# A change to a kernel

A Trainium2 kernel in raw Bass. Each change is traced through the code before it is run; then its result is given, and at the end why.

## The inputs

From the reference program:

~~~python
D_MODEL = 1024
BATCH = 1
SEQ = 256
DEPTH = 2
HEAD_DIM = 64
SB_HEADS = (3 * D_MODEL) // (8 * HEAD_DIM)
FOX_HEADS = (3 * D_MODEL) // (8 * HEAD_DIM)
SB_DIM = SB_HEADS * HEAD_DIM
FOX_DIM = FOX_HEADS * HEAD_DIM
POOL_WINDOWS = (2, 4, 8, 16)
POOL_DIM = D_MODEL // 4
POOL_GROUP = POOL_DIM // len(POOL_WINDOWS)
MIX_DIM = SB_DIM + FOX_DIM + POOL_DIM
SPLIT_POINTS = [SB_DIM, 2 * SB_DIM, 3 * SB_DIM,
                3 * SB_DIM + FOX_DIM, 3 * SB_DIM + 2 * FOX_DIM, 3 * SB_DIM + 3 * FOX_DIM,
                3 * SB_DIM + 3 * FOX_DIM + FOX_HEADS]
C_IN = 3 * SB_DIM + 3 * FOX_DIM + FOX_HEADS + POOL_DIM
Q_BLOCK = 128
MEM_LEN = 256
XA_HEADS = 4
XA_HEAD_DIM = D_MODEL // XA_HEADS
D_FF = ((8 * D_MODEL // 3 + 255) // 256) * 256
N_EXPERTS = 8
TOP_K = 2
MOE_BLOCK = 256
N_DENSE = (DEPTH + 1) // 2
N_MOE = DEPTH // 2
EPS = 1e-6
kernel_name = 'hymba_sb_fox_pool_moe_trunk'
_drawn_inputs = setup_inputs
def setup_inputs(seed: int = 0) -> dict:
    key = jax.random.key(seed)
    ks = jax.random.split(key, 26)
    f32 = jnp.float32
    def nrm(k, shape, fan_in):
        return jax.random.normal(k, shape, f32) * (fan_in ** -0.5)
    def gain(k, shape):
        return 1.0 + 0.05 * jax.random.normal(k, shape, f32)
    return {
        'x': jax.random.normal(ks[0], (BATCH, SEQ, D_MODEL), f32),
        'mem': jax.random.normal(ks[1], (BATCH, MEM_LEN, D_MODEL), f32),
        'mix_norm_pre': gain(ks[2], (DEPTH, D_MODEL)),
        'mix_norm_post': gain(ks[3], (DEPTH, D_MODEL)),
        'w_in': nrm(ks[4], (DEPTH, D_MODEL, C_IN), D_MODEL),
        'b_forget': 2.0 + 0.5 * jax.random.normal(ks[5], (DEPTH, FOX_HEADS), f32),
        'pool_w': nrm(ks[6], (DEPTH, len(POOL_WINDOWS), POOL_GROUP, POOL_GROUP), POOL_GROUP),
        'pool_scale': 1.0 + 0.1 * jax.random.normal(ks[7], (DEPTH, POOL_DIM), f32),
        'w_out': nrm(ks[8], (DEPTH, MIX_DIM, D_MODEL), MIX_DIM),
        'xa_norm_pre': gain(ks[9], (DEPTH, D_MODEL)),
        'xa_norm_post': gain(ks[10], (DEPTH, D_MODEL)),
        'mem_norm': gain(ks[11], (DEPTH, D_MODEL)),
        'xa_wq': nrm(ks[12], (DEPTH, D_MODEL, D_MODEL), D_MODEL),
        'xa_wkv': nrm(ks[13], (DEPTH, D_MODEL, 2 * D_MODEL), D_MODEL),
        'xa_wo': nrm(ks[14], (DEPTH, D_MODEL, D_MODEL), D_MODEL),
        'ffn_norm_pre': gain(ks[15], (DEPTH, D_MODEL)),
        'ffn_norm_post': gain(ks[16], (DEPTH, D_MODEL)),
        'dense_w_gate': nrm(ks[17], (N_DENSE, D_MODEL, D_FF), D_MODEL),
        'dense_w_up': nrm(ks[18], (N_DENSE, D_MODEL, D_FF), D_MODEL),
        'dense_w_down': nrm(ks[19], (N_DENSE, D_FF, D_MODEL), D_FF),
        'router_w': nrm(ks[20], (N_MOE, D_MODEL, N_EXPERTS), D_MODEL),
        'moe_w_gate': nrm(ks[21], (N_MOE, N_EXPERTS, D_MODEL, D_FF), D_MODEL),
        'moe_w_up': nrm(ks[22], (N_MOE, N_EXPERTS, D_MODEL, D_FF), D_MODEL),
        'moe_w_down': nrm(ks[23], (N_MOE, N_EXPERTS, D_FF, D_MODEL), D_FF),
    }
def setup_inputs(seed=0):
    import zlib
    import numpy as np
    out = dict(_drawn_inputs(seed))
    spreads = {}
    factors = {}
    for name, (base, spread) in spreads.items():
        noise = np.random.default_rng([zlib.crc32(name.encode()), seed]).standard_normal(out[name].shape)
        drawn = base * np.exp(spread * noise) if base else spread * noise
        out[name] = __import__('jax').numpy.asarray(drawn.astype(out[name].dtype))
    for name, factor in factors.items():
        out[name] = (out[name] * factor).astype(out[name].dtype)
    return out
~~~

## The kernel

This version passes the check below. Parts that the changes do not touch are left out, as marked.

~~~python
from contextlib import ExitStack, nullcontext
import numpy as np
import concourse.bass as bass
from concourse import mybir
ALU = mybir.AluOpType
ACT = mybir.ActivationFunctionType
AX_X = mybir.AxisListType.X
F32 = mybir.dt.float32
F32R = mybir.dt.float32r
I32 = mybir.dt.int32
U32 = mybir.dt.uint32
P = 128
D = 1024
SEQ = 256
DEPTH = 2
KT = D // P
# ... lines 17 to 31 left out
HALF = 512
BANKS = 8
# ... lines 34 to 45 left out
HALVES = 4
HALF_PIECE = PIECE // 2
WIDE = 2 * FFC
WIDE_STEPS = 6
GROUPS = 4
UNITS = ((1, 0, 6), (0, 0, 3), (3, 0, 6), (0, 3, 6), (2, 0, 6), (6, 0, 6), (5, 0, 3), (4, 0, 6), (5, 3, 6), (7, 0, 6))
COUNT_UNITS = len(UNITS)
# ... lines 53 to 91 left out
C_MOE = (DEPTH - 1) * (PIECES + MIXER) + PIECES
TOTAL = C_MOE + MIXER * EXPERTS
def of_step(s):
    return 2 if s < WIDE_STEPS - 1 else 1
def in_stream():
    order = []
    for u, (_, start, stop) in enumerate(UNITS):
# ... lines 99 to 105 left out
STREAM = in_stream()
PLACE_OF = {what: C_MOE + n for n, what in enumerate(STREAM)}
PIECES_BEFORE = [sum(what[0] < u for what in STREAM) for u in range(COUNT_UNITS + 1)]
assert len(STREAM) == MIXER * EXPERTS
def piece(u, kind, s, i=0):
    return PLACE_OF[u, kind, s, i]
# ... lines 112 to 115 left out
def rows_at(u, s, where):
    _, start, stop = UNITS[u]
# ... lines 118 to 134 left out
        at = slice(n * FFC, (n + 1) * FFC)
# ... lines 136 to 172 left out
def build(nc, a, out, consts_dram):
    with ExitStack() as ctx:
        def sb(name, shape, dt=F32):
            return ctx.enter_context(nc.sbuf_tensor(name, shape, dt))
        def sem(name):
            return ctx.enter_context(nc.semaphore(name))
        banks = ctx.enter_context(nc.psum_tensor("banks", [P, BANKS, HALF], F32))
# ... lines 180 to 216 left out
        with ExitStack() as as_parts:
            share_parts = as_parts.enter_context(nc.sbuf_tensor("share_parts", [P, 4096], F32R))
        after_heads = sb("after_heads", [P, 4096])
        with ExitStack() as as_low:
            rows_low = as_low.enter_context(nc.sbuf_tensor("rows_low", [P, 2, KT, SEQ], F32R))
        token_rows = sb("token_rows", [P, 2, KT, SEQ])
        rows_high = sb("rows_high", [P, KT, P], F32R)
        piece_high = sb("piece_high", [P, HALVES, HALF_PIECE], F32R)
# ... lines 225 to 271 left out
        y_high = view(share_parts, 0, 2, D)
# ... lines 273 to 315 left out
        gate_slot = view(small, 204, 2)
# ... lines 317 to 348 left out
        fox_scored, fox_masked, fox_exp, fox_prob, fox_turned, fox_pt, fox_out, fox_high, fox_mix = (
            sem(f"fox_{n}") for n in ("scored", "masked", "exp", "prob", "turned", "pt", "out", "high", "mix"))
        sb_scored, sb_soft, sb_kept, sb_summed, sb_logw, sb_wt, sb_out, sb_high, sb_mix = (
            sem(f"sb_{n}") for n in ("scored", "soft", "kept", "summed", "logw", "wt", "out", "high", "mix"))
        xa_scored, xa_max, xa_exp, xa_prob, xa_turned, xa_pt, xa_out, xa_high, xa_mix = (
            sem(f"xa_{n}") for n in ("scored", "max", "exp", "prob", "turned", "pt", "out", "high", "mix"))
# ... lines 355 to 365 left out
        rest_done, half_done = sem("rest_done"), sem("half_done")
        half_high, half_low = sem("half_high"), sem("half_low")
        rows_high_ready, rows_low_ready = sem("rows_high_ready"), sem("rows_low_ready")
# ... lines 369 to 374 stand in the diff
        chosen_ready = sem("chosen_ready")
        rank_full, rank_ready = sem("rank_full"), sem("rank_ready")
        place_ready, place_rows_ready = sem("place_ready"), sem("place_rows_ready")
        gathered, x_ready = sem("gathered"), sem("x_ready")
        spread_full, spread_ready = sem("spread_full"), sem("spread_ready")
        sum_full, sum_added = sem("sum_full"), sem("sum_added")
# ... lines 381 to 385 left out
        def wait_moved(eng, n):
            for who, moved in enumerate((tile_act, tile_dve)):
# ... lines 388 to 390 left out
        def highs_before(n):
            names = [None] + DEPTH * [name for name, _ in ORDER]
# ... lines 393 to 415 left out
        def split_tile(layer, stage, i):
            src = banks[:, tile(layer, stage, i) % BANKS, :]
            if stage == "pool":
                g, d = G_POOL + 2 * layer + i, 2 * PAIRS + i
                return [(mix_high[:, d, :], src[:, 0:SEQ], gcols[:, g:g + 1], mix_low[:, d, :])]
            parts = []
            for j in range(2):
                d = 2 * i + j
                g = GAIN_OF[stage] + KT * layer + d
                high, low = (mix_high, mix_low) if stage == "xaT" else (x_high, x_low)
                parts.append((high[:, d, :], src[:, j * SEQ:(j + 1) * SEQ], gcols[:, g:g + 1], low[:, d, :]))
            return parts
        def plain_tile(move, layer, stage, i):
            src = banks[:, tile(layer, stage, i) % BANKS, 0:SEQ]
            cols = slice(i // 2 * FFC, (i // 2 + 1) * FFC)
            if stage == "f":
                return move(forget[0:HEADS, 0, :], src[0:HEADS, :])
            if stage == "u":
                return move(u_pad[:, i, PAD:], src)
            if stage == "fqk":
                for h in (2 * (i % PAIRS), 2 * (i % PAIRS) + 1):
                    ins = move((fox_q if i < PAIRS else fox_k)[own_rows(h), h, :], src[own_rows(h), :],
                               HD ** -0.5 if i < PAIRS else 1.0)
                return ins
            if stage == "sqk":
                return move(qkT[:, 2 * PAIRS + i, :], src, HD ** -0.5 if i < PAIRS else 1.0)
            if stage == "xk":
                return move(xkT[:, i, :], src)
            if stage == "xq":
                return move(xqT[:, i, :], src, XHD ** -0.5)
# ... lines 446 to 449 left out
            return move(dst[:, i % 2, cols], src)
        c_moe = C_MOE
        def width(s):
            return of_step(s) * FFC
        def blocks_per_step(s):
            return width(s) // P
        def wait_mixed(eng, c):
            eng.wait_ge(mixed, MIXER + (c - c_moe + 1))
# ... lines 458 to 463 left out
        def turned_of(s):
            return view(banks[:, 7, :], 0, GROUPS, P)[:, 0:2 * of_step(s), :]
        def turned_wide(s):
            both = banks[:, 4:6, :].rearrange("p a b -> p (a b)")
            return view(both, 0, GROUPS, SEQ)[:, 0:2 * of_step(s), :]
        def halves_at(e, s):
            at = 2 if is_last(e, s) else 0
            return range(at, at + of_step(s))
        def columns_at(e, s):
            return slice(P, 2 * P) if is_last(e, s) else slice(0, P)
        def rows_bank(groups):
            return 7 if groups < GROUPS else 6
        def count_of(eng, e):
            return eng.value_load(count_i[0:1, UNITS[e][0]:UNITS[e][0] + 1], min_val=0, max_val=SEQ)
        def experts(eng, name, do):
            for e in range(COUNT_UNITS):
# ... lines 480 to 486 left out
                else:
                    eng.br_cond(tokens < MOST[here - 1] + 1, f"{name}_under{here}_{e}", f"{name}_at{here}_{e}")
                    with nc.body(f"{name}_at{here}_{e}", valid_engines=[eng.engine]):
                        eng.br_cond(tokens < MOST[here] + 1, f"{name}_class{here}_{e}", f"{name}_over{here}_{e}")
                with nc.body(f"{name}_class{here}_{e}", valid_engines=[eng.engine]):
# ... lines 492 to 494 left out
        def other_classes(eng, name, do):
            for e in range(COUNT_UNITS):
                tokens, here, before = counts[name][e], STRAIGHT.get(e, 1), chosen_in[name][e]
                def choose(label, classes):
                    with nc.body(f"{name}_{label}_{e}", parent=before, valid_engines=[eng.engine]):
                        if len(classes) == 1:
                            eng.br(f"{name}_class{classes[0]}_{e}")
                            return
                        rest = "_".join(str(groups) for groups in classes[1:])
                        eng.br_cond(tokens < MOST[classes[0]] + 1, f"{name}_class{classes[0]}_{e}", f"{name}_of{rest}_{e}")
                    choose(f"of{rest}", classes[1:])
                if here > 0:
                    choose(f"under{here}", list(range(0, here)))
                choose(f"over{here}", list(range(here + 1, GROUPS + 1)))
                for groups in range(0, GROUPS + 1):
                    if groups != here:
                        with nc.body(f"{name}_class{groups}_{e}", parent=before, valid_engines=[eng.engine]):
# ... lines 512 to 517 left out
        def decay_rows(h, at):
            first_row = HD - HD * (h % 2) + at
            return slice(first_row, first_row + HEADS)
        def head_bank(layer, b):
# ... lines 522 to 534 stand in the diff
            if groups == 3:
                return banks[:, 6, 3 * P + block:3 * P + block + 1]
            return banks[:, 7, SEQ + block:SEQ + block + 1]
        more_from = c_moe + RAW
# ... lines 539 to 549 left out
        def half_number(c, half):
            return 2 * (c - c_moe) + half
        def halves(e, kind, s):
            return [(piece(e, kind, s, i), half) for i in range(of_step(s)) for half in range(2)]
# ... lines 554 to 561 stand in the diff
            return raw_at(c)[:, half * HALF_PIECE:(half + 1) * HALF_PIECE]
        h_last = view(raw_at(TOTAL), 0, TT, D)
        gpost_last = raw_at(TOTAL + 1)[:, 0:D]
# ... lines 565 to 573 left out
        def _(sp):
# ... lines 575 to 590 left out
            def load(c, r=0, n=None):
# ... lines 592 to 599 left out
                elif RAW <= c < more_from:
                    sp.wait_ge(low_ready, r * RAW + (c - RAW + 1))
                src = a["pieces"][bass.ds(n + c, 1), :, :].rearrange("o p n -> p (o n)") if n is not None else a["pieces"][c]
                sp.dma_start(raw_at(c), src).then_inc(raw_in[slot(c)], 16)
# ... lines 604 to 635 left out
        def _(pool):
# ... lines 637 to 652 left out
            for layer in range(DEPTH):
# ... lines 654 to 666 left out
                for c in range(2):
                    u = u_pad[:, c, :]
                    end = PAD + SEQ
                    def wider(dst, src, shift):
                        lo = 2 * shift - 1
                        chain(pool.tensor_tensor(dst[:, lo:end], src[:, lo:end], src[:, lo - shift:end - shift], ALU.add))
# ... lines 673 to 677 left out
                    for half, src in enumerate((run_a, run_b)):
                        rows = slice(64 * half, 64 * half + 64)
                        chain(pool.tensor_tensor(pool_r[rows, c, :], src[rows, PAD:end], inv_count[rows, c, :], ALU.mult))
# ... lines 681 to 694 left out
            def places_of_rows(e):
                n = UNITS[e][0]
                pool.wait_ge(spread_full, e)
                for t in range(TT):
# ... lines 699 to 702 left out
                    for i, again in enumerate(rank_again):
# ... lines 704 to 719 left out
        def _(act):
# ... lines 721 to 725 left out
            def move(out_, in_, scale=1.0):
                return act.activation(out_, in_, ACT.Copy, scale=scale)
# ... lines 728 to 761 left out
            def take(layer, stage, i):
                n = tile(layer, stage, i)
                if splits(layer, stage):
                    act.wait_ge(tile_full, n + 1)
                    for dst, src, gain, _ in split_tile(layer, stage, i):
                        ins = move(dst, src, gain)
                    ins.then_inc(tile_high, 1)
                elif stage in NORMED:
                    act.wait_ge(tile_full, n + 1)
                    rms_part(norm(layer, 2 * NORMED.index(stage) + 1), i % 2, i // 2, 4, banks[:, n % BANKS, 0:FFC])
                elif MOVER[n] == 0:
# ... lines 773 to 801 left out
            def head_front(layer, i):
# ... lines 803 to 809 left out
                for t, cols in enumerate((slice(0, P), slice(P, TRI))):
# ... lines 811 to 898 left out
            def expert(e, groups):
                blocks, bank = blocks_of(groups), rows_bank(groups)
                def take_silu(s):
                    wait_mixed(act, piece(e, "gate", s, of_step(s) - 1))
# ... lines 903 to 905 left out
                    elif groups == 1:
                        ins = act.activation(inner[s % 2][:, 0:width(s) // 2], banks[:, 4, 0:width(s) // 2], ACT.Silu)
                    elif groups < GROUPS:
# ... lines 909 to 912 left out
                def take_spread(at):
                    act.wait_ge(spread_full, e + 1)
                    for block in range(blocks):
                        move(gate_slot[:, block:block + 1], gate_column(groups, block))
                    move(spread[:, 0:blocks, :].rearrange("p a b -> p (a b)"),
                         banks[:, at, 0:blocks * SEQ]).then_inc(spread_ready, 1)
                start, stop = UNITS[e][1:]
                last = stop - 1
                def next_rows(s, where):
                    what = rows_at(e, s, where)
                    if what == "spread":
                        take_spread(5 if groups == 3 and where == "mid" else bank)
                    elif what is not None:
                        take_rows(e + 1, what, bank)
# ... lines 927 to 941 stand in the diff
                        else:
                            act.wait_ge(half_done, c - 2 - c_moe + 1)
                    if half == 0:
# ... lines 945 to 949 left out
                def take_last_turned():
                    act.wait_ge(hidden_turned, step_at(e, last) + 1)
                    if of_step(last) == 2:
                        move(turned_parts[:, 0, 0:2, :], turned_of(last)[:, 0:2, :]).then_inc(first_high, 1)
                    else:
                        move(turned_parts[:, 0, 0:2, :], turned_of(last)).then_inc(turned_high, 1)
                        act.nop().then_inc(first_high, 1)
                def take_rest_turned():
                    act.wait_ge(first_turned, e + 1)
                    wait_mixed(act, piece(e, "down", last - 1, 1))
                    move(turned_parts[:, 0, 2:4, :], turned_of(last)[:, 2:4, :]).then_inc(turned_high, 1)
                def split_expert():
# ... lines 962 to 969 left out
                    for s in range(start, stop):
                        ups = halves(e, "up", s)
                        downs = halves(e, "down", s - 1) if s > start else []
# ... lines 973 to 987 left out
                        next_rows(s, "out")
                    take_last_turned()
                    next_rows(last, "mid")
# ... lines 991 to 996 stand in the diff
                        make_high(c, half)
                    take_output()
                if groups == 3:
                    return split_expert()
                act.nop().then_inc(rest_silu, stop - start)
                act.nop().then_inc(turned_high, stop - start)
# ... lines 1003 to 1008 stand in the diff
                        next_rows(s, where)
                take_output()
            act.preload_act_table_set("natural_log_exp_and_others")
            act.dma_start(gcols[:, :], a["gains"]).then_inc(vectors_in, 16)
            for layer in range(DEPTH):
                pre(layer, 0)
                if layer == 0:
                    split(0, 0)
                    act.wait_ge(vectors_in, 16)
                    act.nop().then_inc(tile_act, 1)
# ... lines 1019 to 1095 left out
        def _(dve):
# ... lines 1097 to 1104 left out
            def normed(n, t, dst, src):
                return dve.tensor_scalar(dst[:, t, :], src[:, t, :], inv_rms(n, t), None, ALU.mult)
# ... lines 1107 to 1109 left out
            def give_gain(dst, src, at, post=gpost):
                return dve.tensor_tensor(dst, src, post[:, at], ALU.mult)
# ... lines 1112 to 1114 left out
            def move(out_, in_, scale=1.0):
                return dve.tensor_scalar(out_, in_, scale, None, ALU.mult)
            def low(out_, in_, high, gain=None):
                if gain is None:
                    return dve.tensor_tensor(out_, in_, plain(high), ALU.subtract)
                return dve.scalar_tensor_tensor(out=out_, in0=in_, scalar=gain, in1=plain(high), op0=ALU.mult,
                                                op1=ALU.subtract)
            def split(layer, c, r=0):
                dve.wait_ge(high_ready, r * RAW + (c + 1))
                low(low_at(c), raw_at(c), high_at(c)).then_inc(low_ready, 1)
            def take(layer, stage, i):
                n = tile(layer, stage, i)
                if splits(layer, stage):
                    dve.wait_ge(tile_high, highs_before(n) + 1)
                    for high, src, gain, dst in split_tile(layer, stage, i):
                        ins = low(dst, src, high, gain)
                    ins.then_inc(tile_dve, 1)
                elif stage in NORMED:
# ... lines 1133 to 1140 left out
                elif MOVER[n] == 1:
# ... lines 1142 to 1173 left out
            def head_front(layer, i):
# ... lines 1175 to 1178 left out
                for t, cols in enumerate((slice(0, P), slice(P, TRI))):
# ... lines 1180 to 1190 left out
                for t, cols in enumerate((slice(0, P), slice(P, TRI))):
# ... lines 1192 to 1194 left out
            def heads(layer):
                for i in range(1, HEADS + 2):
# ... lines 1197 to 1205 left out
                    if i >= 2 and i % 2 == 1:
                        pair = (i - 3) // 2
                        dve.wait_ge(sb_high, PAIRS * layer + pair + 1)
                        low(mix_low[:, pair, :], head_bank(layer, 7)[:, 0:SEQ], mix_high[:, pair, :]).then_inc(sb_mix, 1)
                        dve.wait_ge(fox_high, PAIRS * layer + pair + 1)
                        low(mix_low[:, PAIRS + pair, :], head_bank(layer, 6)[:, 0:SEQ],
# ... lines 1212 to 1225 left out
            def xa_heads(layer):
                for i in range(2, XH + 2):
# ... lines 1228 to 1232 left out
                    low(mix_low[:, both, :].rearrange("p a b -> p (a b)"), cross_bank(layer, 4 + j % 2),
# ... lines 1234 to 1241 left out
            def take_hidden(n, last=False):
                dve.wait_ge(hT_half, n + 1)
                high, dst = hT_last if last else (hT_high, hT_low)
                low(dst, hidden, high).then_inc(hT_ready, 1)
# ... lines 1246 to 1261 left out
            def take_output(layer, c):
                dve.wait_ge(gpost_in, 16 * (3 * layer + 3))
                before = parts_before(layer, "y")
                for t in range(TT):
# ... lines 1266 to 1269 left out
                    for hh in (1, 0):
                        at = slice(hh * HALF, (hh + 1) * HALF)
# ... lines 1272 to 1289 left out
            def add_share(e, i):
                t, hh = i // 2, i % 2
                dve.wait_ge(sum_full, e * 4 + (i + 1))
                dst = res[:, t, hh * HALF:(hh + 1) * HALF]
# ... lines 1294 to 1297 left out
            def expert(e, groups):
                blocks = blocks_of(groups)
                def multiply(s):
                    dve.wait_ge(silu_ready, step_at(e, s) + 1)
                    wait_mixed(dve, piece(e, "up", s, of_step(s) - 1))
# ... lines 1303 to 1305 left out
                    elif groups == 1:
                        some, up = inner[s % 2][:, 0:width(s) // 2], banks[:, 5, 0:width(s) // 2]
                    elif groups < GROUPS:
# ... lines 1309 to 1312 left out
                def take_turned(s):
# ... lines 1314 to 1317 left out
                    elif groups == 1:
                        parts = halves_at(e, s)
                        ins = move(turned[:, parts[0]:parts[-1] + 1, 0:P], turned_of(s)[:, 0:len(parts), :])
                    elif groups == 2:
                        ins = move(turned[:, 0:2 * of_step(s), columns_at(e, s)], turned_of(s))
                    elif groups == 3:
                        dve.wait_ge(turned_high, step_of(e, s) + 1)
                        some = slice(0, blocks_per_step(s))
                        ins = low(turned_parts[:, 1, some, :], turned_of(s), turned_parts[:, 0, some, :])
                    else:
                        ins = move(turned[:, 0:2 * of_step(s), :], turned_wide(s))
                    ins.then_inc(hT_ready, 1)
# ... lines 1330 to 1338 stand in the diff
                            add_share(e - 1, i)
                def take_last_turned():
                    if of_step(last) == 2:
                        dve.wait_ge(first_high, e + 1)
                        low(turned_parts[:, 1, 0:2, :], turned_of(last)[:, 0:2, :],
                            turned_parts[:, 0, 0:2, :]).then_inc(first_turned, 1)
                    else:
                        take_turned(last)
                        dve.nop().then_inc(first_turned, 1)
                def take_rest_turned():
                    dve.wait_ge(turned_high, step_of(e, last) + 1)
                    low(turned_parts[:, 1, 2:4, :], turned_of(last)[:, 2:4, :], turned_parts[:, 0, 2:4, :]).then_inc(hT_ready, 1)
                def multiply_rest(s):
                    dve.wait_ge(rest_silu, step_of(e, s) + 1)
                    used = slice(0, QUARTER * blocks_per_step(s))
                    rest = inner_rest[s % 2][used, :]
                    dve.tensor_tensor(rest, rest, banks[used, 6, P:2 * P], ALU.mult).then_inc(rest_hidden, 1)
# ... lines 1356 to 1359 left out
                def make_low(c, half):
                    dve.wait_ge(half_high, half_number(c, half) + 1)
                    if half == 0:
                        dve.wait_ge(rest_done, c - c_moe + 1)
                    low(low_half(c, half), raw_half(c, half), high_half(c, half)).then_inc(half_low, 1)
                def split_expert():
                    dve.wait_ge(rows_high_ready, e + 1)
                    low(rows_low[:, e % 2, :, 0:P], token_rows[:, e % 2, :, 0:P], rows_high[:, :, :]).then_inc(rows_low_ready, 1)
                    for c, half in halves(e, "gate", start):
                        make_low(c, half)
                    for s in range(start, stop):
                        ups = halves(e, "up", s)
                        downs = halves(e, "down", s - 1) if s > start else []
# ... lines 1373 to 1377 left out
                        else:
                            add_shares((0, 1))
# ... lines 1380 to 1386 left out
                        else:
                            add_shares((2, 3))
                        if s < last:
                            for c, half in halves(e, "gate", s + 1):
                                make_low(c, half)
                    take_last_turned()
# ... lines 1393 to 1398 stand in the diff
                        make_low(c, half)
                    take_output()
                if groups == 3:
                    return split_expert()
                dve.nop().then_inc(rest_hidden, stop - start)
                dve.nop().then_inc(rest_ready, stop - start)
# ... lines 1405 to 1418 stand in the diff
                    take_turned(last)
                take_output()
            def make_row(t):
                dve.scalar_tensor_tensor(out=xn[:, t, :], in0=h_res[:, t, :], scalar=inv_rms(norm(DEPTH - 1, 4), t), in1=gpre,
                                         op0=ALU.mult, op1=ALU.mult).then_inc(row_gained, 1)
            def low_rows(pair):
                at = slice(pair * SEQ, (pair + 1) * SEQ)
                dve.wait_ge(row_high, TT)
                low(xn_low[:, :, at], xn[:, :, at], xn_high[:, :, at]).then_inc(row_low, 1)
            def route():
# ... lines 1429 to 1452 left out
                low_rows(0)
# ... lines 1454 to 1457 left out
                for pair in range(1, ROW_PAIRS):
                    low_rows(pair)
# ... lines 1460 to 1489 left out
            for layer in range(DEPTH):
# ... lines 1491 to 1498 left out
                low(f_low, w_forget[:, layer, :, :], f_high).then_inc(forget_low, 1)
# ... lines 1500 to 1568 left out
        def _(pe):
# ... lines 1570 to 1736 left out
            def down(c, at, n, begin=False, halves=False):
# ... lines 1738 to 1740 left out
                for b in range(TT):
                    for hh in range(2):
                        for j in range(FPS):
                            ins = product(banks[:, 2 * b + hh, :],
                                          parts(hT_last if halves else (hT_high, hT_low), every, j, slice(b * P, (b + 1) * P)),
                                          parts(wt, every, j, slice(hh * HALF, (hh + 1) * HALF)),
# ... lines 1747 to 1750 left out
            def step(c, at, n, begin=False):
                gate_or_up(c, at, 0, before=n)
                gate_or_up(c + 1, (at + 1) % SPLIT, 1, before=n)
                down(c + 2, (at + 2) % SPLIT, n - 1, begin)
            def gather(e, pair, bank):
                pe.wait_ge(place_ready, TT * (e + 1))
                for d in (2 * pair, 2 * pair + 1):
                    for h, part in enumerate((xn_high, xn_low)):
                        for t in range(TT):
                            ins = pe.matmul(banks[:, bank, d % 2 * SEQ:(d % 2 + 1) * SEQ], part[:, t, d * P:(d + 1) * P],
                                            place[:, t, :], start=(h == 0 and t == 0), stop=(h == 1 and t == TT - 1),
                                            skip_group_check=True)
                ins.then_inc(gathered, 1)
# ... lines 1764 to 1769 stand in the diff
                        for m in range(blocks):
                            for n, part in enumerate((y_high, y_low(e))):
                                ins = pe.matmul(banks[:, i, :], spread[:, m, t * P:(t + 1) * P],
                                                part[:, m, hh * HALF:(hh + 1) * HALF], start=(m == 0 and n == 0),
                                                stop=(m == blocks - 1 and n == 1))
                        ins.then_inc(sum_full, 1)
                with pe.If(counts["pe"][e] < P + 1):
                    add(1)
                with pe.Else():
                    add(2)
            def expert(e, groups):
                blocks, bank = blocks_of(groups), rows_bank(groups)
# ... lines 1782 to 1785 left out
                def wait_first_rows(i):
                    pe.wait_ge(x_ready, i + 1)
                    pe.wait_ge(x_by_dve, i + 1)
                    if i:
                        pe.nop().then_inc(x_ready, len(FIRST_BY_DVE))
                def plain_product(dst, stay, move, start, stop):
                    return pe.matmul(dst, stay, move, start=start, stop=stop, skip_group_check=True)
                def columns(half, s):
                    kind, dst = ("gate", "up")[half], banks[:, 4 + half, :]
                    per, w = KT // of_step(s), width(s)
                    for i in range(of_step(s)):
                        c = piece(e, kind, s, i)
# ... lines 1798 to 1801 left out
                        for k in range(per):
                            first, last = i == 0 and k == 0, i == of_step(s) - 1 and k == per - 1
# ... lines 1804 to 1807 left out
                            elif groups == 1:
# ... lines 1809 to 1812 left out
                            elif groups == 2:
                                ins = plain_product(dst[:, 0:w], x[:, i * per + k, 0:P], wt[:, k, :], first, last)
                            else:
                                for b in range(blocks):
# ... lines 1817 to 1819 left out
                def rest_columns(half, s):
                    kind, per = ("gate", "up")[half], KT // of_step(s)
                    for i in range(of_step(s)):
                        c = piece(e, kind, s, i)
# ... lines 1824 to 1827 left out
                        for k in range(per):
                            for q in range(blocks_per_step(s)):
                                ins = plain_product(banks[q * QUARTER:(q + 1) * QUARTER, 6, half * P:(half + 1) * P],
                                                    x[:, i * per + k, P:P + QUARTER], wt[:, k, q * P:(q + 1) * P],
                                                    i == 0 and k == 0, i == of_step(s) - 1 and k == per - 1)
                        ins.then_inc(rest_done, 1)
                def count_half(ins, half):
                    ins.then_inc(mixed if half else half_done, 1)
                def split_columns(which, s):
                    kind, dst = ("gate", "up")[which], banks[:, 4 + which, 0:width(s)]
                    per = KT // of_step(s) // 2
                    at = 0
                    for c, half in halves(e, kind, s):
                        pe.wait_ge(half_low, half_number(c, half) + 1)
                        w_h, w_l = (view(t, 0, per, width(s)) for t in (high_half(c, half), low_half(c, half)))
                        for k in range(per):
                            ins = product(dst, (rows_high[:, at, :], rows_low[:, e % 2, at, 0:P]), (w_h[:, k, :], w_l[:, k, :]),
# ... lines 1845 to 1847 left out
                def split_outputs(s, of=None, ready=True):
# ... lines 1849 to 1852 left out
                    for i in range(of_step(s)) if of is None else of:
                        c = piece(e, "down", s, i)
                        for j in range(FPS):
                            pe.wait_ge(half_low, half_number(c, j) + 1)
                            w_h, w_l = high_half(c, j), low_half(c, j)
                            for hh in range(2):
                                half = slice(hh * HALF, (hh + 1) * HALF)
# ... lines 1860 to 1862 left out
                def turn(s):
                    pe.wait_ge(hidden_ready, step_at(e, s) + 1)
                    if groups == GROUPS:
                        for b in range(blocks):
# ... lines 1867 to 1869 left out
                    else:
                        for j in range((1, of_step(s))[groups] if groups < 2 else blocks_per_step(s)):
# ... lines 1872 to 1876 left out
                def outputs(s, of=None):
# ... lines 1878 to 1880 left out
                    for i in range(of_step(s)) if of is None else of:
                        c = piece(e, "down", s, i)
# ... lines 1883 to 1885 left out
                        for hh in range(2):
                            half = slice(hh * HALF, (hh + 1) * HALF)
                            if groups == 1:
                                for j in range(FPS):
                                    own = slice(j * HALF_BLOCK, (j + 1) * HALF_BLOCK)
                                    at = halves_at(e, s)
                                    if of_step(s) == 2:
# ... lines 1893 to 1896 left out
                            elif groups == 2:
# ... lines 1898 to 1900 left out
                            else:
                                for b in range(blocks):
# ... lines 1903 to 1906 left out
                def quarter_outputs(s, of=range(2)):
# ... lines 1908 to 1910 left out
                    for hh in of:
                        for q in range(blocks_per_step(s)):
                            if hh == 0 and q % 2 == 0:
                                wait_loaded(pe, piece(e, "down", s, q // 2))
                            own = slice(q * QUARTER, (q + 1) * QUARTER)
                            wt = view(raw_at(piece(e, "down", s, q // 2)), 0, FPS, D)
                            ins = plain_product(banks[own, hh, :], turned[:, halves_at(e, s)[0], own],
                                                wt[:, q % 2, hh * HALF:(hh + 1) * HALF], s == start, True)
                            if hh and q % 2:
                                ins.then_inc(mixed, 1)
                def rest_outputs(s):
# ... lines 1922 to 1924 left out
                    for i in range(of_step(s)):
                        wait_loaded(pe, piece(e, "down", s, i))
                    for hh in range(2):
                        for q in range(blocks_per_step(s)):
                            own = slice(q * QUARTER, (q + 1) * QUARTER)
                            wt = view(raw_at(piece(e, "down", s, q // 2)), 0, FPS, D)
                            ins = plain_product(banks[own, 2 + hh, :], turned_rest[:, own],
                                                wt[:, q % 2, hh * HALF:(hh + 1) * HALF], s == start, True)
                            if hh and q % 2:
                                ins.then_inc(rest_done, 1)
                def scatter(at_bank):
                    n = UNITS[e][0]
                    pe.wait_ge(place_rows_ready, TT * (e + 1))
                    for m in range(blocks):
# ... lines 1939 to 1948 left out
                    for m in range(blocks):
# ... lines 1950 to 1958 left out
                def wait_rows_taken():
                    what, rows_pending[0] = rows_pending[0], None
                    if what == "spread":
                        pe.wait_ge(spread_ready, e + 1)
                    elif what is not None:
# ... lines 1964 to 1974 left out
                def serial_expert():
                    for s in range(start, stop):
# ... lines 1977 to 1980 left out
                        if e and s == start:
                            share(e - 1, range(4))
# ... lines 1983 to 1992 left out
                def split_expert():
                    for s in range(start, stop):
# ... lines 1995 to 1997 left out
                            pe.wait_ge(rest_ready, step_of(e, s))
                        rest_columns(0, s)
                        rest_columns(1, s)
# ... lines 2001 to 2018 stand in the diff
                            wait_rows_taken()
                            turn(s)
                            next_rows(s, "mid")
                            rest_outputs(s)
                            split_outputs(s - 1, range(1, 2))
                        elif s > start:
                            split_outputs(s - 1)
                            next_rows(s, "out")
                    if of_step(last) == 2:
# ... lines 2028 to 2038 left out
                pe.nop().then_inc(rest_turned, stop - start)
                pe.nop().then_inc(rest_done, PIECES_BEFORE[e + 1] - PIECES_BEFORE[e])
                pe.nop().then_inc(half_done, PIECES_BEFORE[e + 1] - PIECES_BEFORE[e])
                if groups == GROUPS:
                    return serial_expert()
                which = quarter_outputs if groups == 0 else outputs
                for s in range(start, stop):
                    if s == start + (stop - start) // 2:
# ... lines 2047 to 2060 stand in the diff
                    if s == last:
                        which(s - 1, range(1))
                        next_rows(s, "mid")
# ... lines 2064 to 2066 left out
                    elif s > start:
# ... lines 2068 to 2072 left out
            pe.nop().then_inc(tile_full, 1)
            keep_busy(banks[:, 0, :], AT_START)
            for layer in range(DEPTH):
# ... lines 2076 to 2118 left out
                if layer == 0:
# ... lines 2120 to 2124 left out
                    down(c + MIXER - 1, 2, STEPS - 1, halves=True)
                    pe.nop().then_inc(hidden_turned, STEPS)
# ... lines 2127 to 2132 left out
                for n, k in enumerate((0, 1, 4, 5, 2, 3, 6, 7)):
# ... lines 2134 to 2161 left out
                share(COUNT_UNITS - 1, range(4))
# ... lines 2163 to 2182 left out
~~~

## The check

Each version is built for the chip and then run in the instruction-level simulator with its race detector on. The run must end, and the outputs must be finite and agree with the reference within bounds. A version can fail by a data race, a semaphore race, a deadlock, NaN or inf, wrong values, a read of memory that it has not written, or a refusal by the build. The simulator fills memory that was never written with NaN and refuses most reads of bytes that still belong to an earlier tile.

## Change 1, to the kernel above

~~~diff
--- before.py
+++ after.py
@@ -369,6 +369,7 @@
         turned_high = sem("turned_high")
         first_high, first_turned = sem("first_high"), sem("first_turned")
         y_high_ready, y_low_ready = sem("y_high_ready"), sem("y_low_ready")
+        rest_high_ready, rest_low_ready = sem("rest_high_ready"), sem("rest_low_ready")
         logits_full, logits_moved, logits_back = sem("logits_full"), sem("logits_moved"), sem("logits_back")
         router_widened = sem("router_widened")
         gap_ready, gap_exp = sem("gap_ready"), sem("gap_exp")
@@ -522,13 +523,14 @@
             return banks[:, (tile(layer, "pool") + b) % BANKS, :]
         def cross_bank(layer, b):
             return banks[:, (tile(layer, "xq") + b) % BANKS, :]
-        def output_parts(e, blocks):
-            low_rows = y_low(e)
-            if blocks == 1:
-                return [(y_high[:, 0, j * HALF:(j + 1) * HALF], low_rows[:, 0, j * HALF:(j + 1) * HALF], banks[:, j, :],
-                         gate_slot[:, 0:1]) for j in range(2)]
-            return [(y_high[:, j, :], low_rows[:, j, :], banks[:, 2 * j:2 * j + 2, :].rearrange("p a b -> p (a b)"),
-                     gate_slot[:, j:j + 1]) for j in range(2)]
+        def output_block(e, j):
+            return (y_high[:, j, :], y_low(e)[:, j, :], banks[:, 2 * j:2 * j + 2, :].rearrange("p a b -> p (a b)"),
+                    gate_slot[:, j:j + 1])
+        def output_parts(e, groups):
+            if groups == GROUPS:
+                return [output_block(e, j) for j in range(2)]
+            return [(y_high[:, 0, j * HALF:(j + 1) * HALF], y_low(e)[:, 0, j * HALF:(j + 1) * HALF], banks[:, j, :],
+                     gate_slot[:, 0:1]) for j in range(2)]
         def gate_column(groups, block):
             if groups == GROUPS:
                 return banks[:, 7, block:block + 1]
@@ -554,8 +556,7 @@
         def high_half(c, half):
             return piece_high[:, half_number(c, half) % HALVES, :]
         def y_low(e):
-            at = 2 * ((PIECES_BEFORE[e + 1] + 1) % 2)
-            return piece_high[:, at:at + 2, :]
+            return rows_low[:, e % 2, :, :].rearrange("p k s -> p (k s)").rearrange("p (b d) -> p b d", b=2)
         def low_half(c, half):
             return raw_low_at(c)[:, half * HALF_PIECE:(half + 1) * HALF_PIECE]
         def raw_half(c, half):
@@ -927,15 +928,18 @@
                 def take_output():
                     act.wait_ge(spread_ready, e + 1)
                     wait_mixed(act, piece(e, "down", last, of_step(last) - 1))
-                    for high, _, src, of_slot in output_parts(e, blocks):
+                    for high, _, src, of_slot in output_parts(e, groups):
                         move(high, src, of_slot).then_inc(y_high_ready, 1)
+                def take_rest_output():
+                    act.wait_ge(spread_ready, e + 1)
+                    act.wait_ge(rest_done, piece(e, "down", last, of_step(last) - 1) - c_moe + 1)
+                    high, _, src, of_slot = output_block(e, 1)
+                    move(high, src, of_slot).then_inc(rest_high_ready, 1)
                 def take_rest(s):
                     act.wait_ge(rest_done, piece(e, "up", s, of_step(s) - 1) - c_moe + 1)
                     used = slice(0, QUARTER * blocks_per_step(s))
                     act.activation(inner_rest[s % 2][used, :], banks[used, 6, 0:P], ACT.Silu).then_inc(rest_silu, 1)
                 def make_high(c, half):
-                    if e and c - c_moe == PIECES_BEFORE[e] + 1 and half == 0:
-                        act.wait_ge(sum_full, 4 * e)
                     if c - c_moe >= PIECES_BEFORE[e] + 2:
                         if half:
                             wait_mixed(act, c - 2)
@@ -991,6 +995,7 @@
                     downs = halves(e, "down", last)
                     for c, half in downs[:2]:
                         make_high(c, half)
+                    take_rest_output()
                     if of_step(last) == 2:
                         take_rest_turned()
                     for c, half in downs[2:]:
@@ -1003,6 +1008,7 @@
                 act.nop().then_inc(half_high, 2 * (PIECES_BEFORE[e + 1] - PIECES_BEFORE[e]))
                 act.nop().then_inc(rows_high_ready, 1)
                 act.nop().then_inc(first_high, 1)
+                act.nop().then_inc(rest_high_ready, 1)
                 for s in range(start, stop):
                     take_silu(s)
                     for where in ("up", "out", "mid"):
@@ -1330,9 +1336,13 @@
                 start, stop = UNITS[e][1:]
                 last = stop - 1
                 def take_output():
-                    for j, (high, rest, src, of_slot) in enumerate(output_parts(e, blocks)):
+                    for j, (high, rest, src, of_slot) in enumerate(output_parts(e, groups)):
                         dve.wait_ge(y_high_ready, 2 * e + j + 1)
                         low(rest, src, high, of_slot).then_inc(y_low_ready, 1)
+                def take_rest_output():
+                    dve.wait_ge(rest_high_ready, e + 1)
+                    high, rest, src, of_slot = output_block(e, 1)
+                    low(rest, src, high, of_slot).then_inc(rest_low_ready, 1)
                 def add_shares(which):
                     if e:
                         for i in which:
@@ -1393,6 +1403,7 @@
                     downs = halves(e, "down", last)
                     for c, half in downs[:2]:
                         make_low(c, half)
+                    take_rest_output()
                     if of_step(last) == 2:
                         take_rest_turned()
                     for c, half in downs[2:]:
@@ -1405,14 +1416,15 @@
                 dve.nop().then_inc(half_low, 2 * (PIECES_BEFORE[e + 1] - PIECES_BEFORE[e]))
                 dve.nop().then_inc(rows_low_ready, 1)
                 dve.nop().then_inc(first_turned, 1)
+                dve.nop().then_inc(rest_low_ready, 1)
                 for s in range(start, stop):
                     if s > start and groups < GROUPS:
                         take_turned(s - 1)
-                    if s == start:
+                    if s == start and groups:
                         add_shares((0, 1))
                     multiply(s)
                     if s == start:
-                        add_shares((2, 3))
+                        add_shares((2, 3) if groups else range(4))
                     if groups == GROUPS:
                         take_turned(s)
                 if groups < GROUPS:
@@ -1764,6 +1776,7 @@
             def share(e, halves):
                 pe.wait_ge(spread_ready, e + 1)
                 pe.wait_ge(y_low_ready, 2 * (e + 1))
+                pe.wait_ge(rest_low_ready, e + 1)
                 def add(blocks):
                     for i in halves:
                         t, hh = i // 2, i % 2
@@ -2001,18 +2014,20 @@
                         if s > start:
                             rest_outputs(s - 1)
                         else:
-                            if e:
-                                share(e - 1, range(4))
                             pe.wait_ge(rows_low_ready, e + 1)
                         pe.wait_ge(silu_ready, step_at(e, s))
                         split_columns(0, s)
                         if s > start:
                             wait_rows_taken()
                             turn(s - 1)
+                        elif e:
+                            share(e - 1, (0, 1))
                         turn_rest(s)
                         split_columns(1, s)
                         if s > start:
                             pe.wait_ge(hT_ready, step_at(e, s - 1) + 1)
+                        elif e:
+                            share(e - 1, (2, 3))
                         next_rows(s, "up")
                         if s == last:
                             split_outputs(s - 1, range(1))
@@ -2047,14 +2062,14 @@
                         ahead = pe.mark_branch_hint_location()
                     pe.wait_ge(silu_ready, step_at(e, s))
                     columns(0, s)
-                    if e and s == start:
+                    if e and s == start and groups:
                         share(e - 1, (0, 1))
                     if s > start:
                         wait_rows_taken()
                         turn(s - 1)
                     columns(1, s)
                     if e and s == start:
-                        share(e - 1, (2, 3))
+                        share(e - 1, (2, 3) if groups else range(4))
                     if s > start:
                         pe.wait_ge(hT_ready, step_at(e, s - 1) + 1)
                     next_rows(s, "up")
~~~

### Trace

1. The diff, in order.
- New semaphores `rest_high_ready` and `rest_low_ready`.
- `output_parts` now takes `groups`. `output_block(e, 1)` covers banks 2 and 3, `y_high[:, 1, :]` and `gate_slot[:, 1:2]`. Groups 3 now uses the two half-rows of block 0.
- `y_low(e)` moves from `piece_high` to `rows_low[:, e % 2]`.
- ScalarE: `take_output` takes `groups`, `take_rest_output` is new, and the `sum_full` wait in `make_high` goes. Non-split units get a nop.
- VectorE: its own `take_rest_output`, a nop, and `add_shares` reordered for groups 0.
- TensorE: `share` waits on `rest_low_ready`. The split path moves `share` to halves (0, 1) and (2, 3). Groups 0 runs `range(4)` after `columns(1, s)`.

2. Shape of the new `y_low`. `rows_low[:, e % 2, :, :]` is [128, 8, 256]. It flattens to 2048 and splits with b=2 to [128, 2, 1024]. Block 0 is k = 0..3 and block 1 is k = 4..7. The dtype stays F32R, as `piece_high` was. In the low operation, PSUM supplies only `src`; `y_high` and the gate are in SBUF, all from partition 0. VectorE may take one PSUM tensor, so the operands are legal.

3. Does `rows_low` share bytes with something live? It is allocated inside `as_low`, which closes before `token_rows`, of the same shape, is made. The two therefore appear to be one memory, and `low(rows_low[:, e % 2, :, 0:P], token_rows[:, e % 2, :, 0:P], ...)` works in place. So `y_low(e)` overwrites unit e's own input rows.
- Their TensorE readers are `rest_columns` (columns P onward), `split_columns`, and `columns` on the plain path.
- In the last step of a split unit, TensorE issues `rest_columns(0/1)`, `split_columns(0)`, `split_columns(1)`, and only then `rest_outputs(s)`.
- The rest write waits for `rest_high_ready`, after ScalarE's `rest_done` wait on the last down piece. The Trainium skill's TensorE page says matmuls complete in program order, so every TensorE read of those rows has ended.
- Block 0 waits for `mixed` on the last down piece, later still.

4. Who overwrites `y_low(e)`? `take_rows(e + 1, ...)` in unit e writes the other parity. In unit e+1, `take_rows(e + 2, ...)` writes parity e again. On the printed TensorE paths `share(e, ...)` precedes `next_rows(s, "up")` at s == start:
- the split path has (2, 3) directly before it;
- groups 0 has `range(4)` before it;
- groups 1 and 2 have (2, 3) before it.
The gather follows the share's matmuls and ScalarE moves rows only after it. `serial_expert` shares at its start; its row calls are left out. With e=0, slot 0 holds `y_low(0)`, unit 1 shares it, then fills slot 0 for unit 2. The same holds up to e=9, whose share is the final `share(COUNT_UNITS - 1, range(4))`.

5. Does dropping the `sum_full` wait expose `piece_high`? `y_low` no longer lives there. The first two pieces of a unit have no other wait, so their four half slots could still be read by the unit before. ScalarE's `take_output` there waited for `mixed` through its last down piece. TensorE counts that after reading all highs, and it had waited on `half_low`, so VectorE's reads ended too. The removal is covered.

6. Value of the new `rest_done` wait. Each piece adds one; `rest_outputs` adds at hh=1 for each odd q. With `of_step(last) == 2`, q=1 gives the next-to-last count and q=3 the last, `PIECES_BEFORE[e + 1]`. With one piece, q=1 gives it. The wait equals that total, so both banks 2 and 3 are complete. Afterwards TensorE writes banks 0 and 1 through `split_outputs`. VectorE reads 2 and 3 only after ScalarE's increment. No bank collision follows.

7. Could the new wait close a cycle? ScalarE makes `downs[:2]`, whose `c - 2` is `down(last - 1, 0)`, finished by `split_outputs(s - 1, range(1))`. It then waits for `rest_outputs(last)`, which TensorE reaches after `turn(s)` and `next_rows(s, "mid")`; ScalarE's own "mid" call comes earlier. VectorE's `make_low` for that piece already waits for `rest_done`. `take_rest_turned` waits for `down(last - 1, 1)`, issued by TensorE after `rest_outputs(s)` with no need of the rest output. The `spread_ready` wait is met by then, since "up", "out" and "mid" were all taken.

8. Shares in the split path at s == start. TensorE runs rest columns, `split_columns(0)`, shares (0, 1), `turn_rest`, `split_columns(1)`, shares (2, 3). VectorE makes all gate lows before its loop, so `split_columns(0)` can finish. The shares that `add_shares((0, 1))` waits for are issued before `turn_rest` asks for `multiply_rest`. Whether the up lows precede `add_shares((2, 3))` rests on left-out lines 1380 to 1386. The visible tail puts `add_shares((2, 3))` just before the next step's gate lows, which fits that order. For groups 0, VectorE multiplies first and adds all four after; TensorE does `columns(1, s)` before `range(4)`, so the orders agree.

9. Can a nop count stand in for the wrong event? For split unit e, VectorE waits `rest_high_ready >= e + 1`. If e+1 is not split, ScalarE's nop also increments it, and the skill's PSUM page warns that a nop does not wait for engine completion. Before that nop ScalarE issues the rest move, then two `take_output` moves gated on `mixed`.
- With two down pieces, VectorE's second-piece lows follow its rest low, and `mixed` needs them; VectorE is strict FIFO, so the wait has already been met.
- With one piece that chain is missing. The nop then follows only by issue order, two large moves and a branch later. An early nop needs the rest move still unfinished behind those two.
- `rest_low_ready` has the same shape; `share` also waits on `y_low_ready`, whose increments come from later VectorE work in FIFO order, which protects the data.
The residual question is confined to `rest_high_ready`; nothing printed shows it firing early.

10. `y_high[:, 1, :]` is written earlier than before. Its old reader, `share(e - 1)`, ended before the `rest_done` that gates it. Its next TensorE reader, `share(e)`, waits for `rest_low_ready`. `gate_slot` is rewritten only after a later `spread_full`, which TensorE signals after the share. Whether `turned_parts` overlaps `share_parts` is in left-out lines.

11. Groups 4 still gets both blocks from `output_parts`; groups 0 to 2 get the same block 0 halves as before; groups 3 gets block 0 plus the rest block, and `add(2)` reads both. `y_high_ready` keeps two counts per unit.

12. Weighing: no certain fault appears. The riskiest access is `y_low(e)` over the rows of its own unit, closed by `rest_done` and `mixed` on the last down piece and by `share` ahead of `next_rows(s, "up")`. The leftover risks are the nop count of step 9 and unseen aliases or order. The forecast is a pass, with a semaphore race or data race as the next possibility.

Verdict before the run: it passes the check (chance of passing: 72 in 100).

### Result

The version failed with a semaphore race.

~~~text
SemaphoreRace: Activation (I-2491) increments semaphore 206:rest_high_ready from 4 to 5 and is not ordered after DVE (I-6791)'s wait for it >= 4, which can be met by Activation (I-2469) (incremented it to 4) and also by this update: on hardware the wait may pass after either.
~~~

## Trying a fix

Step 9 found it: DVE's wait for 4 is unit 3, which has one last down piece; Activation's 4-to-5 update is unit 4's nop. That nop must follow the rest move's completion, so it needs a wait for `e`. `rest_low_ready` has the same shape and gets the same cure.

~~~diff
--- before.py
+++ after.py
@@ -1009,4 +1009,5 @@
                 act.nop().then_inc(rows_high_ready, 1)
                 act.nop().then_inc(first_high, 1)
+                act.wait_ge(rest_high_ready, e)
                 act.nop().then_inc(rest_high_ready, 1)
                 for s in range(start, stop):
@@ -1417,4 +1418,5 @@
                 dve.nop().then_inc(rows_low_ready, 1)
                 dve.nop().then_inc(first_turned, 1)
+                dve.wait_ge(rest_low_ready, e)
                 dve.nop().then_inc(rest_low_ready, 1)
                 for s in range(start, stop):
~~~

Each earlier unit adds exactly one to each semaphore, so a wait for `e` orders the nop after every increment that the other engine's wait counted. Those increments were issued earlier by the same engine and need nothing issued after the new wait, so no cycle forms. At e = 0 the wait asks for zero. What remains is a second race or an alias on left-out lines that the first message hid. Chance of passing: 85 in 100.

The patched version passed the check.

The run confirms that the two waits together clear the race; neither hunk ran alone, and the patched version was not run on a chip. The patch cures the fault. The opening `rest_high_ready` and `rest_low_ready` nops of a non-split unit give up issue before the rest operation finishes. "That nop must follow the rest move's completion" is too narrow: order after VectorE's wait for that move would also do.

## Why change 1 failed

The settled rule is that an increment which a wait did not count is safe when ordered after that wait, or after the increments that the wait counted. Unit 4's nop was ordered after neither VectorE's wait in unit 3 nor the completion of unit 3's rest move, which that wait counted. Before the change, a split unit's second output block used `y_high_ready` and `y_low_ready`, both incremented only by the output operations themselves and by no nop, on every path.

The Trainium skill's PSUM page says that a nop waits only for dispatch, so early reading is possible in principle on a chip. Whether the rest move could still be unfinished by then is not settled.

The trace in hindsight. Step 9 reached the semaphore, the nop and the one-piece case, then dropped them: "nothing printed shows it firing early". Asking whether the nop could overtake the rest move was the right question, but issue order with two large moves between was no answer to it. Its two-piece argument, a return through later lows and `mixed`, gave a sufficient chain, and it had already said "With one piece that chain is missing". `UNITS[3]` ending at 6 with `of_step(5)` = 1 shows that the case arises.

Step 9 also passed `rest_low_ready` because `y_low_ready` protects the data. It did not ask whether unit e's opening VectorE nop is ordered after TensorE's wait in `share(e - 1)`, or after the rest low which that wait counted; but the `y_low_ready` wait, which comes first in `share`, already covers that rest low. Whether the check would object there was not run alone; the patched version orders it. Step 12's pass rested on step 9.

To carry over. When a skipped path keeps a semaphore's count with a nop, trace a chain to that nop from the consumer's previous wait, or from the completion of the increments which that wait counted, for every loop shape, including the one where the last step has a single piece.
